# Encoder block: convolution, bidirectional delta-rule scan, squared-ReLU feed-forward, gated embedding, norms

A Trainium2 kernel in raw Bass, and a series of changes to it. Each change is traced through the code, then its result is given.

The kernel gives each engine its own program in one block and orders them by named semaphores only. Weight slabs stream by DMA through a ring of two `raw` slots; the scalar engine makes the high part, the vector engine the low part, and the tensor engine adds three products per `k` step of a tile into one of the four banks of `dense`. `tile_s` counts finished tiles, and `read_s` counts, per bank, the tiles that have been read, so that the bank may be written again. For a norm after the first the scalar engine squares into the three slots of `sq_t`, the pool engine sums them into `acc` (all but the last two in the final norm), and the tensor engine totals and spreads the result through `extra`. The last gate slab is worked in four quarters, two tiles by two token halves, so that the final norm, rounds 3 and 4, can finish one half early.

## The inputs

The reference program's inputs, by name, type and shape:

~~~text
x: float32 [1, 512, 1024]
p: float32 [1, 1, 512, 256]
g_mix: float32 [1, 1024]
w_in: float32 [1, 1024, 5648]
conv_a: float32 [1, 3, 512]
conv_qkv: float32 [1, 3, 1536]
a_log_f: float32 [1, 4]
a_log_b: float32 [1, 4]
dt_bias_f: float32 [1, 4]
dt_bias_b: float32 [1, 4]
g_dn_norm: float32 [1, 128]
w_a_out: float32 [1, 512, 1024]
w_dn_out: float32 [1, 512, 1024]
w_o: float32 [1, 1024, 1024]
g_ffn: float32 [1, 1024]
w_ff1: float32 [1, 1024, 4096]
w_ff2: float32 [1, 4096, 1024]
g_ple: float32 [1, 1024]
w_ple_gate: float32 [1, 1024, 1024]
w_ple_proj: float32 [1, 256, 1024]
g_final: float32 [1024]
~~~

## The kernel

This version passes the check below. Parts that the changes do not touch are left out, as marked.

~~~python
from contextlib import ExitStack
import numpy as np
import concourse.bass as bass
from concourse import mybir
ALU = mybir.AluOpType
ACT = mybir.ActivationFunctionType
F32 = mybir.dt.float32
F32R = mybir.dt.float32r
BF16 = mybir.dt.bfloat16
P = 128
TOK = 512
D = 1024
KD = D // P
H = 4
NC = TOK // P
LEVELS = 7
EPS = 1e-6
DIRS = 2
SLAB = 2048
UNITS = 16
S_PP = 0
S_K, S_Q, S_V = 1, 3, 5
S_BXC = 7
S_WA = 13
S_GA = 15
S_Z = 19
S_GD = 21
S_WD = 25
S_WO = 27
S_FF = 31
FF_GROUPS = 4
FF_SLABS = 8
S_PG = S_FF + FF_GROUPS * FF_SLABS
N_SLABS = S_PG + 4
RING = 2
HI_PARTS, LO_PARTS = 2, 4
SQ = 3
C_GMIX, C_GFFN, C_GPLE, C_GFIN = 0, 8, 16, 24
C_CONVA = 32
C_CONVQ = C_CONVA + 12
C_GDN = C_CONVQ + 36
C_ALOG = C_GDN + 1
C_DTB = C_ALOG + 8
C_PARITY = C_DTB + 8
C_PICK = C_PARITY + 2 * LEVELS
C_W16 = C_PICK + H * H
N_COLS = C_W16 + KD * 16
def tiles_of(s):
    if s in (S_WA, S_WA + 1, S_WD, S_WD + 1):
        return 4
    return 8 if s == S_PP else 2
def first_tile(s):
    return sum(tiles_of(r) for r in range(s))
ORDER = [c for n in range(NC // 2) for c in (n, NC - 1 - n)]
DELTA = {}
def _put(unit, *what):
    DELTA.setdefault(unit, []).append(what)
# ... lines 58 to 81 left out
def chunk_of(n, d):
    return n if d == 0 else NC - 1 - n
def pair(n, d):
    return DIRS * n + d + 1
HALF = TOK // 2
T_LAST = first_tile(N_SLABS - 1)
def chunks_of(r):
    return range(NC) if r < 3 else range(NC // 2 * (r - 3), NC // 2 * (r - 2))
def tokens_of(r):
    return slice(chunks_of(r)[0] * P, (chunks_of(r)[-1] + 1) * P)
def added(r, k):
    return sum(KD - 2 + (q in (1, 2)) for q in range(r)) + max(k, 1)
def level(i, l):
    return i * LEVELS + l + 1
def upper(i, l):
    return i * (LEVELS - 1) + l
def encoder_block(nc, x_t, p_t, stream, cols_in, masks_in, levels_in, out, ple_kept):
    with ExitStack() as ctx:
        def sb(name, shape, dt=F32):
            return ctx.enter_context(nc.sbuf_tensor(name, shape, dt))
        def sem(name):
            return ctx.enter_context(nc.semaphore(name))
# ... lines 104 to 123 left out
        KB = 256
        arena_stack = ExitStack()
        arena = arena_stack.enter_context(nc.sbuf_tensor("arena", [P, 118 * KB], F32))
        def carve(start_kb, *shape):
            flat = arena[:, start_kb * KB:start_kb * KB + int(np.prod(shape))]
            names = " ".join(f"a{i}" for i in range(len(shape)))
            sizes = {f"a{i}": shape[i] for i in range(1, len(shape))}
            return flat.rearrange(f"p ({names}) -> p {names}", **sizes) if len(shape) > 1 else flat
# ... lines 132 to 200 left out
        dense = ctx.enter_context(nc.psum_tensor("dense", [P, 4, TOK], F32))
        extra = ctx.enter_context(nc.psum_tensor("extra", [P, 4, TOK], F32))
# ... lines 203 to 208 left out
        sq_s, acc_s, sqsum_s = sem("square_made"), sem("square_added"), sem("squares_summed")
        ms_s, root_s, col_s = sem("mean_made"), sem("root_made"), sem("rstd_made")
        rbps_s, rb_s = sem("rstd_spread"), sem("rstd_copied")
        nf_s, nhi_s, nlo_s, nlp_s = (sem("norm_made"), sem("norm_hi_made"), sem("norm_lo_made"),
                                     sem("norm_lo_made_by_pool"))
        w16h_s, w16l_s, ba_s, bat_s = sem("w16_hi_made"), sem("w16_lo_made"), sem("ba_done"), sem("ba_t_copied")
        batr_s, bac_s = sem("ba_transposed"), sem("ba_copied")
        beta_s, abs_s, exp_s, aexp_s = sem("beta_made"), sem("alpha_abs"), sem("alpha_exp"), sem("a_exp")
        g_s, gsum_s, ecol_s = sem("gate_made"), sem("gate_sums"), sem("decay_columns")
        ksq_s, kroot_s, qsq_s = sem("k_sq_made"), sem("k_root"), sem("q_sq_made")
        tap_s, silu_s, qsquare_s, ss_s, tr_s = (sem("centre_tap"), sem("silu_made"), sem("q_squared"),
                                             sem("q_summed"), sem("kv_transposed"))
        ksquare_s, qrow_s, qturn_s = sem("k_squared"), sem("q_rows_copied"), sem("q_rows_turned")
        kcopy_s, vcopy_s = sem("k_tok_made"), sem("v_tok_made")
        yd_s, yh_s, yl_s = sem("y_dn_made"), sem("y_hi_made"), sem("y_lo_made")
        sigau_s, mg_s = sem("gate_a_applied"), sem("merged")
        gm_s, gb_s, dsum_s, dexp_s = sem("gates_spread"), sem("gates_b_spread"), sem("decay_sums"), sem("decay_exp")
        kk_s, qk_s, p_s = sem("kk_done"), sem("qk_done"), sem("qk_decayed")
        v_s, vm_s, xvx_s, xu_s = sem("ax_done"), sem("ax_masked"), sem("xax_done"), sem("inverse_updated")
        turn_s, xt_s, z_s, y_s = sem("inverse_turned"), sem("turned_copied"), sem("z_made"), sem("y_made")
        trix_s, triqk_s = sem("x_half_made"), sem("qk_half_made")
        sread_s, r_s, qs_s = sem("state_read"), sem("r_made"), sem("qs_added")
        xr_s, w_s, wd_s = sem("solved"), sem("w_made"), sem("w_decayed")
        in_s, ds_s, oadd_s, st_s = sem("intra_done"), sem("ds_done"), sem("o_added"), sem("state_made")
        omean_s, oroot_s, onorm_s, otr_s = (sem("o_mean"), sem("o_root"), sem("o_normed"),
                                            sem("o_transposed"))
        hp_s = sem("ple_added")
        hh_s, hf_s, hl_s = sem("hid_hi_made"), sem("hid_squared"), sem("hid_lo_made")
        ph_s, pl_s, gp_s = sem("p_hi_made"), sem("p_lo_made"), sem("ple_gate")
        spill_s, ple_in_s = sem("ple_stored"), sem("ple_landed")
        gain_s, fin_s, finp_s = sem("final_gain"), sem("final_made"), sem("final_made_by_pool")
        dv_s = sem("vector_steps")
        ac_s = sem("scalar_steps")
        FF_T0 = first_tile(S_FF)
        assert FF_T0 % 4 == 0 and FF_SLABS % RING == 0
        def bank(u):
            return dense[:, u % 4, :]
        def split_view(t, s, nk=KD):
            return t[:, s % RING, :].rearrange("p (k n) -> p k n", k=nk)
        def conv_col(i, tap):
            at = C_CONVQ + tap * 3 * H + (i + H if i < H else i - H if i < 2 * H else i)
            return cols[:, at:at + 1]
        def over_heads(m):
            return m.unsqueeze(1).broadcast_to([P, H, P])
        def heads_of(flat):
            return flat.rearrange("p (h n) -> p h n", h=H)
        def part(t, slot, q, parts):
            return t[:, slot, q * SLAB // parts:(q + 1) * SLAB // parts]
        def scan_banks(n, d):
            return (0, 1) if n > 0 and d == 0 else (2, 3)
        def slot_of(n, d):
            return d if n > 0 else 0
        def wait_read(eng, u):
            eng.wait_ge(read_s[u % 4], u // 4 + 1)
        def tile_ends(s, j):
            nk = UNITS // tiles_of(s)
            return j // nk if j % nk == nk - 1 else None
        def spread_bank(r):
            return 2 if r == 4 else 0
        block = ctx.enter_context(nc.Block())
        @block.sync
        def _(sp):
# ... lines 271 to 278 left out
            def slab_pair(i):
                for r in range(RING):
                    sp.wait_ge(lo_s, i * (RING * LO_PARTS) + LO_PARTS * (r + 1 - RING))
                    sp.dma_start(raw[:, r, :], stream[bass.ds(i * RING + r, 1)].rearrange("s p n -> p (s n)"))\
                      .then_inc(raw_s[r], 16)
            before_x = S_WD // RING + 1
            with sp.Fori(1, before_x) as i:
                slab_pair(i)
            sp.wait_ge(otr_s, H)
            sp.dma_start(h_t, x_t).then_inc(x2_in_s, 16)
            with sp.Fori(before_x, N_SLABS // RING) as i:
                slab_pair(i)
# ... lines 291 to 293 left out
            for half in range(2):
                t = slice(half * HALF, (half + 1) * HALF)
                for done, count, at, n in ((fin_s, 3, 0, 3), (finp_s, 1, 5, 1), (fin_s, 5, 3, 2), (finp_s, 3, 6, 2)):
                    sp.wait_ge(done, half * (5 if done is fin_s else 3) + count)
                    sp.dma_start(out[:, at:at + n, t], h_t[:, at:at + n, t]).then_inc(out_s, 16)
            sp.wait_ge(out_s, 16 * 8)
            sp.wait_ge(spill_s, 32)
        @block.tensor
        def _(pe):
            mm = nc.tensor.matmul
            def three(o, wh, wl, ah, al, first, last):
                mm(o, wh, ah, start=first, stop=False)
                mm(o, wh, al, start=False, stop=False)
                return mm(o, wl, ah, start=False, stop=last)
# ... lines 308 to 322 left out
            def norm_total(r, a, sq):
                alone = [] if r in (1, 2) else [KD - 1] if r == 0 else [KD - 2, KD - 1]
                pe.wait_ge(acc_s, added(min(r, 3), KD - 1 - len(alone)))
                for c in chunks_of(r):
                    ins = mm(extra[:, c, 0:1], a[:, c * P:(c + 1) * P], ones[:, 0:1], start=True, stop=not alone)
                if alone:
                    pe.wait_ge(sq_s, (r + 1) * KD if r == 0 else 4 * KD + 2 * (r - 3))
                for k in alone:
                    for c in chunks_of(r):
                        ins = mm(extra[:, c, 0:1], sq[:, k % SQ, c * P:(c + 1) * P], ones[:, 0:1],
                                 start=False, stop=k == alone[-1])
                ins.then_inc(sqsum_s, 1)
            def norm_spread(r):
                pe.wait_ge(col_s, r + 1)
                for c in chunks_of(r):
                    last = mm(extra[:, spread_bank(r), c * P:(c + 1) * P],
                              norm_t[:, 3, c:c + 1].broadcast_to([P, P]), ident, start=True, stop=True)
                last.then_inc(rbps_s, 1)
            def small_projection():
                pe.wait_ge(w16h_s, 1)
                pe.wait_ge(w16l_s, 1)
                wh = w16_hi[:].rearrange("p (k n) -> p k n", k=KD)
                wl = w16_lo[:].rearrange("p (k n) -> p k n", k=KD)
                for k in range(KD):
                    last = three(extra[0:16, 1, :], wh[:, k, :], wl[:, k, :], act_hi[:, k, :], act_lo[:, k, :],
                                 k == 0, k == KD - 1)
                last.then_inc(ba_s, 1)
            def turn_projection():
                pe.wait_ge(bat_s, 1)
                for c in range(NC):
                    last = nc.tensor.transpose(extra[:, 1, 16 * c:16 * c + 16], ba_t[0:16, c * P:(c + 1) * P],
                                               ident[0:16, 0:16])
                last.then_inc(batr_s, 1)
# ... lines 356 to 363 left out
            def square_sums(h):
                if h == 0:
                    pe.wait_ge(kcopy_s, 4)
                pe.wait_ge(qsquare_s, h + 1)
                mm(extra[0:H, 3, :], cols[:, C_PICK + H * h:C_PICK + H * (h + 1)], sq_q[:, h % 2, :],
                   start=h == 0, stop=h == H - 1).then_inc(ss_s, 1)
            def turn_squares():
                pe.wait_ge(qrow_s, 1)
                for c in range(NC):
                    last = nc.tensor.transpose(extra[:, 3, c * H:(c + 1) * H], q_rows[0:H, c * P:(c + 1) * P],
                                               ident[0:H, 0:H])
                last.then_inc(qturn_s, 1)
# ... lines 376 to 397 left out
            def heads(o, lhs, rhs):
                for h in range(H):
                    last = mm(o[:, h * P:(h + 1) * P], lhs(h), rhs(h), start=True, stop=True)
                return last
# ... lines 402 to 432 left out
            def level_xax(i, l):
                pe.wait_ge(vm_s, upper(i, l))
                pe.wait_ge(z_s, upper(i, l))
                pe.wait_ge(xt_s, level(i, l - 1))
                heads(extra[:, 1, :], lambda h: z_t[:, h, :], lambda h: ax[:, h, :]).then_inc(xvx_s, 1)
# ... lines 438 to 462 left out
            def scan_write(n, d):
# ... lines 464 to 472 left out
                if n < NC - 1:
                    pe.wait_ge(wd_s, pair(n, d))
                    heads(extra[:, b_r, :], lambda h: k_tok[:, chunk_of(n, d), h, :], lambda h: w_dec[:, d, h, :])\
                        .then_inc(ds_s, 1)
            def delta(what, *at):
                if what in ("decay", "kk", "qk", "ax", "xax", "turn", "read", "solve", "write"):
                    {"decay": decay_sums, "kk": lambda i: products(i, 0), "qk": lambda i: products(i, 1),
                     "ax": level_ax, "xax": level_xax, "turn": turn, "read": scan_read, "solve": scan_solve,
                     "write": scan_write}[what](*at)
# ... lines 482 to 492 left out
            for s in range(S_K, S_FF):
                for j in range(UNITS):
# ... lines 495 to 519 left out
                    if (s, j) == (23, 6):
                        pe.wait_ge(onorm_s, 1)
                        for h in range(H):
                            for c in range(NC):
                                last = nc.tensor.transpose(extra[:, h, c * P:(c + 1) * P], o_acc[:, c, h, :], ident)
                            last.then_inc(otr_s, 1)
            def ff_group(i, first):
                for b in range(FF_SLABS):
                    pe.wait_ge(hi_s, i * (HI_PARTS * FF_SLABS) + HI_PARTS * (S_FF + b + 1))
                    pe.wait_ge(lo_s, i * (LO_PARTS * FF_SLABS) + LO_PARTS * (S_FF + b + 1))
                    wh, wl = split_view(w_hi, S_FF + b), split_view(w_lo, S_FF + b)
                    ah, al = f_src if b < FF_SLABS // 2 else hid_src
                    for m in range(2):
                        u = 2 * b + m
                        pe.wait_ge(read_s[u % 4], i * 4 + (FF_T0 + u) // 4)
                        for k in range(KD):
                            if first and u == 0:
                                pe.wait_ge(nhi_s, 2 * KD + k + 1)
                                pe.wait_ge(nlo_s, KD // 2 + KD + k + 1)
                            if u == FF_SLABS:
                                pe.wait_ge(hh_s, i * 8 + (k + 1))
                                pe.wait_ge(hl_s, i * 8 + (k + 1))
                            last = three(bank(u), wh[:, k, m * P:(m + 1) * P], wl[:, k, m * P:(m + 1) * P],
                                         ah[:, k, :], al[:, k, :], k == 0, k == KD - 1)
                        last.then_inc(tile_s, 1)
                        if first and u == 0:
                            norm_total(1, acc, sq_t)
                        if first and u == 1:
                            norm_spread(1)
            ff_group(0, True)
            with pe.Fori(1, FF_GROUPS) as i:
                ff_group(i, False)
            for s in range(S_PG, N_SLABS - 1):
                for j in range(UNITS):
                    if s == S_PG and j < KD:
                        pe.wait_ge(nhi_s, 3 * KD + j + 1)
                        pe.wait_ge(nlo_s, KD // 2 + 2 * KD + j + 1)
                    unit(s, j, n_src)
                    if (s, j) == (S_PG, 7):
                        norm_total(2, acc, sq_t)
                    if (s, j) == (S_PG, 12):
                        norm_spread(2)
            for q in range(4):
                half, m = divmod(q, 2)
                u = T_LAST + q
                t = slice(half * HALF, (half + 1) * HALF)
                if q == 0:
                    pe.wait_ge(hi_s, HI_PARTS * N_SLABS)
                    pe.wait_ge(lo_s, LO_PARTS * N_SLABS)
                pe.wait_ge(read_s[u % 4], u // 4)
                for k in range(KD):
# ... lines 571 to 581 left out
        def _(act):
            A = nc.scalar.activation
            def split_hi(s, q):
                if q == 0:
                    act.wait_ge(raw_s[s % RING], 16 * (s // RING + 1))
                    if s >= RING:
                        act.wait_ge(tile_s, first_tile(s - RING + 1))
                A(part(w_hi, s % RING, q, HI_PARTS), part(raw, s % RING, q, HI_PARTS), ACT.Copy).then_inc(hi_s, 1)
            def square(r, k, sq, src):
                if k >= SQ:
                    act.wait_ge(acc_s, added(r, k - SQ))
                elif r > 1:
                    act.wait_ge(sqsum_s, r)
                A(sq[:, k % SQ, :], src, ACT.Square).then_inc(sq_s, 1)
            def norm_root(r):
                act.wait_ge(ms_s, r + 1)
                at = slice(chunks_of(r)[0], chunks_of(r)[-1] + 1)
                A(norm_t[:, 1, at], norm_t[:, 0, at], ACT.Sqrt).then_inc(root_s, 1)
            def norm_copy(r):
                act.wait_ge(rbps_s, r + 1)
                A(rb[:, tokens_of(r)], extra[:, spread_bank(r), tokens_of(r)], ACT.Copy).then_inc(rb_s, 1)
            def qkv_tile(i):
                u = first_tile(S_K) + i
                act.wait_ge(tile_s, u + 1)
                A(conv_t[:, i % 2, :], bank(u), ACT.Copy, scale=conv_col(i, 1)).then_inc(tap_s, 1)
                wait_read(act, u)
                to = (k_t, q_t, v_t)[i // H][:, i % H, :]
                A(to, conv_t[:, i % 2, :], ACT.Silu).then_inc(silu_s, 1)
                if H <= i < 2 * H:
                    h = i - H
                    act.wait_ge(silu_s, i + 1)
                    if h > 1:
                        act.wait_ge(ss_s, h - 1)
                    A(sq_q[:, h % 2, :], to, ACT.Square).then_inc(qsquare_s, 1)
            def delta(what, i, l=0):
                if what == "gates" and l == 1:
# ... lines 618 to 633 left out
                if what == "turn":
                    act.wait_ge(turn_s, level(i, l))
                    to = inv if l == 0 else inv_t[:, ORDER[i]]
                    A(to.rearrange("p h n -> p (h n)"), extra[:, 1, :], ACT.Copy).then_inc(xt_s, 1)
                if what == "solve":
                    n, d = i, l
# ... lines 640 to 650 left out
            def finish_tile(s, m):
# ... lines 652 to 654 left out
                elif s < S_WA and (s - S_BXC) % 3 == 0:
# ... lines 656 to 658 left out
                    elif m == 0:
                        act.wait_ge(spill_s, 32)
                    A(b_sb[:, m, :], bank(u), ACT.Copy).then_inc(read_s[u % 4], 1)
                elif s < S_WA and (s - S_BXC) % 3 == 2:
                    i = 2 * ((s - S_BXC) // 3) + m
                    wait_read(act, u)
                    A(y_hi[:, i, :], ya[:, m, :], ACT.Copy).then_inc(yh_s, 1)
                elif S_WA <= s < S_GA:
                    act.wait_ge(tile_s, u + 1)
                    if s == S_WA and m == 0:
                        act.wait_ge(yl_s, H)
                    A(mixed[:, u - first_tile(S_WA), :], bank(u), ACT.Copy).then_inc(read_s[u % 4], 1)
                elif S_GA <= s < S_Z:
                    i = u - first_tile(S_GA)
                    act.wait_ge(tile_s, u + 1)
                    if i > 0:
                        act.wait_ge(sigau_s, i)
                    A(sig_a, bank(u), ACT.Sigmoid).then_inc(read_s[u % 4], 1)
                elif S_Z <= s < S_GD:
# ... lines 678 to 684 left out
                elif S_WD <= s < S_WO:
                    i = u - first_tile(S_WD)
                    act.wait_ge(mg_s, i + 1)
                    act.wait_ge(tile_s, first_tile(S_WD))
                    A(act_hi[:, i, :], mg_f[:, i % 2, :], ACT.Copy).then_inc(nhi_s, 1)
                elif S_WO <= s < S_FF:
                    i = u - first_tile(S_WO)
# ... lines 692 to 696 left out
            for k in range(2):
                A(y_hi[:, k, :], p_in[:, k, :], ACT.Copy).then_inc(ph_s, 1)
            A(norm_t[:, 1, 0:NC], p_in[:, 0, 0:NC], ACT.Square).then_inc(ac_s, 1)
            act.wait_ge(ac_s, 1)
            A(norm_t[:, 2, 0:NC], norm_t[:, 1, 0:NC], ACT.Sqrt).then_inc(ac_s, 1)
            for q in range(HI_PARTS):
                split_hi(S_PP, q)
# ... lines 704 to 706 left out
            def keep(k):
                act.wait_ge(tile_s, k + 1)
                A(ple_out[k // 4][:, k % 4, :], bank(k), ACT.Copy).then_inc(read_s[k % 4], 1)
                if k % 4 == 3:
                    for u in range(k - 3, k + 1):
# ... lines 712 to 720 left out
            for k in range(KD):
                act.wait_ge(nf_s, k + 1)
                A(act_hi[:, k, :], n_f[:, k % 4, :], ACT.Copy).then_inc(nhi_s, 1)
                if k < 4:
                    keep(4 + k)
            act.wait_ge(cols_in_s, 16)
            A(w16_hi[:], cols[:, C_W16:C_W16 + KD * 16], ACT.Copy).then_inc(w16h_s, 1)
            for s in range(S_K, S_FF):
                for j in range(UNITS):
# ... lines 730 to 751 left out
                    if (s, j) == (3, 13):
                        act.wait_ge(ksq_s, 1)
                        A(k_cols[:, 1, :], k_cols[:, 0, :], ACT.Sqrt).then_inc(kroot_s, 1)
                    for step in DELTA.get(s * UNITS + j, ()):
                        delta(*step)
# ... lines 757 to 765 left out
                    if (s, j) == (22, 3):
                        act.wait_ge(omean_s, 1)
                        A(norm_t[:, 1, :], norm_t[:, 0, :], ACT.Sqrt).then_inc(oroot_s, 1)
                    if (s, j) == (23, 10):
                        for h in range(H):
                            act.wait_ge(yd_s, h + 1)
                            A(y_hi[:, h, :], yd_f[:, h % 2, :], ACT.Copy).then_inc(yh_s, 1)
            def ff_group(i, first, last):
                for b in range(FF_SLABS):
                    r = (S_FF + b + 1) % RING
                    act.wait_ge(raw_s[r], i * (16 * FF_SLABS // RING) + 16 * ((S_FF + b + 1) // RING + 1))
                    act.wait_ge(tile_s, i * 16 + (FF_T0 + 2 * b))
                    for q in range(HI_PARTS):
                        A(part(w_hi, r, q, HI_PARTS), part(raw, r, q, HI_PARTS), ACT.Copy).then_inc(hi_s, 1)
                    if first and b == 0:
                        norm_root(1)
                        norm_copy(1)
                    if b < FF_SLABS // 2:
                        for m in range(2):
                            u = 2 * b + m
                            act.wait_ge(read_s[u % 4], i * 4 + ((FF_T0 + u) // 4 + 1))
                            if not first:
                                act.wait_ge(tile_s, i * 16 + FF_T0)
                            A(hid_hi[:, 2 * b + m, :], relu_t[:, m, :], ACT.Square).then_inc(hh_s, 1)
                            if not first or b > 0:
                                act.wait_ge(hl_s, i * 8 + (2 * b + m - 1))
                            A(hid_f[:, m, :], relu_t[:, m, :], ACT.Square).then_inc(hf_s, 1)
                    elif last:
                        for m in range(2):
                            u = 2 * b + m
                            k = u - 8
                            act.wait_ge(read_s[u % 4], i * 4 + ((FF_T0 + u) // 4 + 1))
                            A(act_hi[:, k, :], h_t[:, k, :], ACT.Copy, scale=cols[:, C_GPLE + k:C_GPLE + k + 1])\
                                .then_inc(nhi_s, 1)
                            square(2, k, sq_t, h_t[:, k, :])
            ff_group(0, True, False)
            with act.Fori(1, FF_GROUPS - 1) as i:
                ff_group(i, False, False)
            ff_group(FF_GROUPS - 1, False, True)
            act.wait_ge(tile_s, first_tile(S_PG))
            act.wait_ge(spill_s, 32)
            act.dma_start(ple, ple_kept).then_inc(ple_in_s, 16)
            norm_root(2)
            for q in range(HI_PARTS):
                split_hi(S_PG + 1, q)
            norm_copy(2)
            for s in range(S_PG, N_SLABS - 1):
                if S_PG < s:
                    for q in range(HI_PARTS):
                        split_hi(s + 1, q)
                for m in range(2):
                    i = 2 * (s - S_PG) + m
                    wait_read(act, first_tile(s) + m)
                    A(sig_p[:, m, :], sig_p[:, m, :], ACT.Sigmoid).then_inc(gp_s, 1)
                    act.wait_ge(hp_s, i + 1)
                    square(3, i, sq_t, h_t[:, i, :])
            def gain(k, t):
                A(h_t[:, k, t], h_t[:, k, t], ACT.Copy, scale=cols[:, C_GFIN + k:C_GFIN + k + 1]).then_inc(gain_s, 1)
            act.wait_ge(sq_s, 4 * KD - 2)
            gain(5, slice(0, TOK))
            for q in range(4):
                half, m = divmod(q, 2)
                t = slice(half * HALF, (half + 1) * HALF)
                wait_read(act, T_LAST + q)
                A(sig_p[:, m, t], sig_p[:, m, t], ACT.Sigmoid).then_inc(gp_s, 1)
                act.wait_ge(hp_s, KD - 2 + q + 1)
                act.wait_ge(acc_s, added(3, KD - 2 + m - SQ))
                A(sq_t[:, (KD - 2 + m) % SQ, t], h_t[:, KD - 2 + m, t], ACT.Square).then_inc(sq_s, 1)
                if q == 1:
                    norm_root(3)
                    act.wait_ge(sq_s, 4 * KD)
                    gain(6, t)
                    gain(7, t)
            norm_copy(3)
            norm_root(4)
            act.wait_ge(sq_s, 4 * KD + 2)
            gain(6, t)
            gain(7, t)
            norm_copy(4)
        @block.vector
        def _(dve):
            V = nc.vector
            steps = [0]
            def link(ins):
                steps[0] += 1
                ins.then_inc(dv_s, 1)
                dve.wait_ge(dv_s, steps[0])
            def split_lo(s, q):
                dve.wait_ge(hi_s, HI_PARTS * s + q * HI_PARTS // LO_PARTS + 1)
                V.tensor_tensor(part(w_lo, s % RING, q, LO_PARTS), part(raw, s % RING, q, LO_PARTS),
                                part(w_hi, s % RING, q, LO_PARTS).bitcast(F32), ALU.subtract).then_inc(lo_s, 1)
            def rsqrt_steps(x, root, t, to):
                link(V.reciprocal(root, root))
                link(V.tensor_tensor(t, root, root, ALU.mult))
                link(V.scalar_tensor_tensor(t, t, -0.5, x, ALU.mult, ALU.mult))
                return V.scalar_tensor_tensor(to, t, 1.5, root, ALU.add, ALU.mult)
            def norm_rstd(r):
                dve.wait_ge(sqsum_s, r + 1)
                at = slice(chunks_of(r)[0], chunks_of(r)[-1] + 1)
                x, root, t, to = (norm_t[:, i, at] for i in range(4))
                V.tensor_scalar(x, extra[:, at, 0:1].rearrange("p c o -> p (c o)"), 1.0 / D, EPS,
                                ALU.mult, ALU.add).then_inc(ms_s, 1)
                dve.wait_ge(root_s, r + 1)
                rsqrt_steps(x, root, t, to).then_inc(col_s, 1)
            def qkv_tile(i):
                u = first_tile(S_K) + i
                dve.wait_ge(tap_s, i + 1)
                c = conv_t[:, i % 2, :]
                link(V.scalar_tensor_tensor(c[:, 1:TOK], bank(u)[:, 0:TOK - 1], conv_col(i, 0), c[:, 1:TOK],
                                            ALU.mult, ALU.add))
                V.scalar_tensor_tensor(c[:, 0:TOK - 1], bank(u)[:, 1:TOK], conv_col(i, 2), c[:, 0:TOK - 1],
                                       ALU.mult, ALU.add).then_inc(read_s[u % 4], 1)
            def merged_lo(i):
                dve.wait_ge(nhi_s, KD + i + 1)
                V.tensor_tensor(act_lo[:, i, :], mg_f[:, i % 2, :], act_hi[:, i, :].bitcast(F32), ALU.subtract)\
                    .then_inc(nlo_s, 1)
            def finish_tile(s, m):
# ... lines 883 to 909 left out
                elif S_GA <= s < S_Z:
                    i = u - first_tile(S_GA)
                    wait_read(dve, u)
                    wait_read(dve, first_tile(S_WA) + i)
                    V.tensor_tensor(mixed[:, i, :], mixed[:, i, :], sig_a, ALU.mult).then_inc(sigau_s, 1)
                elif S_WD <= s < S_WO:
                    i = u - first_tile(S_WD)
# ... lines 917 to 927 left out
                elif S_WO <= s < S_FF:
                    i = u - first_tile(S_WO)
                    dve.wait_ge(tile_s, u + 1)
                    dve.wait_ge(x2_in_s, 16)
                    V.tensor_tensor(h_t[:, i, :], h_t[:, i, :], bank(u), ALU.add).then_inc(read_s[u % 4], 1)
                    dve.wait_ge(nhi_s, 2 * KD + i + 1)
                    V.scalar_tensor_tensor(f_lo[:, i, :], h_t[:, i, :], cols[:, C_GFFN + i:C_GFFN + i + 1],
                                           f_hi[:, i, :].bitcast(F32), ALU.mult, ALU.subtract).then_inc(nlo_s, 1)
            def spread(col):
                return col.unsqueeze(2).broadcast_to([P, col.shape[1], P])
            def norm_lo(k):
                dve.wait_ge(nhi_s, k + 1)
                V.tensor_tensor(act_lo[:, k, :], n_f[:, k % 4, :], act_hi[:, k, :].bitcast(F32), ALU.subtract)\
                    .then_inc(nlo_s, 1)
            def log_decays():
# ... lines 943 to 948 left out
                link(V.tensor_tensor(gate[:], ba[:, :, 8:16], dt, ALU.add))
                V.scalar_tensor_tensor(x, al, -1.0, al, ALU.mult, ALU.max).then_inc(abs_s, 1)
                dve.wait_ge(exp_s, 1)
                link(V.tensor_scalar(r, e, 2.0, None, ALU.add))
# ... lines 953 to 1012 left out
            def turned(i, l):
                if l == 0:
                    dve.wait_ge(xt_s, level(i, 0))
                    dve.wait_ge(xu_s, level(i, 0))
                    blocks(i, 1)
            def mask_ax(i, l):
                dve.wait_ge(v_s, upper(i, l))
                V.tensor_tensor(ax, heads_of(extra[:, 0, :]), over_heads(off[l]), ALU.mult).then_inc(vm_s, 1)
# ... lines 1021 to 1063 left out
            def delta(what, *at):
                if what in ("make_k", "make_p", "turn", "ax", "xax", "read", "write"):
                    {"make_k": make_k, "make_p": make_p, "turn": turned, "ax": mask_ax, "xax": update_inverse,
                     "read": scan_read, "write": scan_write}[what](*at)
# ... lines 1068 to 1108 left out
            for s in range(S_K, S_FF):
                for j in range(UNITS):
# ... lines 1111 to 1138 left out
                    if (s, j) == (23, 10):
                        for h in range(H):
                            dve.wait_ge(otr_s, h + 1)
                            wait_read(dve, first_tile(S_Z) + h)
                            if h >= 2:
# ... lines 1144 to 1150 left out
            def ff_group(i, first, last):
                for b in range(FF_SLABS):
                    r = (S_FF + b + 1) % RING
                    for q in range(LO_PARTS):
                        dve.wait_ge(hi_s, i * (HI_PARTS * FF_SLABS)
                                    + (HI_PARTS * (S_FF + b + 1) + q * HI_PARTS // LO_PARTS + 1))
                        V.tensor_tensor(part(w_lo, r, q, LO_PARTS), part(raw, r, q, LO_PARTS),
                                        part(w_hi, r, q, LO_PARTS).bitcast(F32), ALU.subtract).then_inc(lo_s, 1)
                    if first and b == 0:
                        norm_rstd(1)
                        dve.wait_ge(rb_s, 1)
                    for m in range(2):
                        u = 2 * b + m
                        dve.wait_ge(tile_s, i * 16 + (FF_T0 + u + 1))
                        if b < FF_SLABS // 2:
                            if not first or b > 0:
                                dve.wait_ge(hf_s, i * 8 + (u - 1))
                            V.scalar_tensor_tensor(relu_t[:, m, :], bank(u), 0.0, rb, ALU.max, ALU.mult)\
                                .then_inc(read_s[u % 4], 1)
                            dve.wait_ge(hf_s, i * 8 + (u + 1))
                            V.tensor_tensor(hid_lo[:, u, :], hid_f[:, m, :], hid_hi[:, u, :].bitcast(F32), ALU.subtract)\
                                .then_inc(hl_s, 1)
                        else:
                            k = u - 8
                            V.tensor_tensor(h_t[:, k, :], h_t[:, k, :], bank(u), ALU.add).then_inc(read_s[u % 4], 1)
                            if last:
                                dve.wait_ge(nhi_s, 3 * KD + k + 1)
                                V.scalar_tensor_tensor(act_lo[:, k, :], h_t[:, k, :],
                                                       cols[:, C_GPLE + k:C_GPLE + k + 1],
                                                       act_hi[:, k, :].bitcast(F32), ALU.mult, ALU.subtract)\
                                    .then_inc(nlo_s, 1)
# ... lines 1182 to 1186 left out
            for q in range(LO_PARTS):
                split_lo(S_PG + 1, q)
            dve.wait_ge(rb_s, 2)
            dve.wait_ge(ple_in_s, 16)
            for s in range(S_PG, N_SLABS - 1):
# ... lines 1192 to 1194 left out
                for m in range(2):
                    i = 2 * (s - S_PG) + m
                    u = first_tile(s) + m
                    dve.wait_ge(tile_s, u + 1)
                    V.tensor_tensor(sig_p[:, m, :], bank(u), rb, ALU.mult).then_inc(read_s[u % 4], 1)
                    dve.wait_ge(gp_s, i + 1)
                    link(V.tensor_tensor(sig_p[:, m, :], sig_p[:, m, :], ple[:, i, :], ALU.mult))
                    V.tensor_tensor(h_t[:, i, :], h_t[:, i, :], sig_p[:, m, :], ALU.add).then_inc(hp_s, 1)
            def finish(half):
                t = slice(half * HALF, (half + 1) * HALF)
                dve.wait_ge(rb_s, 3 + half)
                for k in range(5):
                    V.scalar_tensor_tensor(h_t[:, k, t], h_t[:, k, t], cols[:, C_GFIN + k:C_GFIN + k + 1], rb[:, t],
                                           ALU.mult, ALU.mult).then_inc(fin_s, 1)
            for q in range(4):
                half, m = divmod(q, 2)
                u, k = T_LAST + q, KD - 2 + m
                t = slice(half * HALF, (half + 1) * HALF)
                dve.wait_ge(tile_s, u + 1)
                V.tensor_tensor(sig_p[:, m, t], bank(u)[:, 0:HALF], rb[:, t], ALU.mult).then_inc(read_s[u % 4], 1)
                dve.wait_ge(gp_s, KD - 2 + q + 1)
                link(V.tensor_tensor(sig_p[:, m, t], sig_p[:, m, t], ple[:, k, t], ALU.mult))
                V.tensor_tensor(h_t[:, k, t], h_t[:, k, t], sig_p[:, m, t], ALU.add).then_inc(hp_s, 1)
                if q == 1:
                    norm_rstd(3)
            finish(0)
            norm_rstd(4)
            finish(1)
        @block.gpsimd
        def _(pool):
            G = nc.gpsimd
            def delta(what, i, l=0):
                if what == "gates" and l == 0:
                    if i == 0:
                        pool.wait_ge(g_s, 1)
                    else:
                        pool.wait_ge(dsum_s, i)
                    for h in range(H):
                        last = G.tensor_scalar(gate_f[:, h, :], incl[0], gate[:, ORDER[i], h:h + 1], None, ALU.mult)
                    last.then_inc(gm_s, 1)
                if what == "turn" and l < LEVELS - 1:
                    if l == 0:
                        pool.wait_ge(xu_s, level(i, 0))
                        pool.wait_ge(p_s, i + 1)
                    else:
                        pool.wait_ge(xt_s, level(i, l))
                    G.tensor_tensor(z_t, inv_t[:, ORDER[i]], over_heads(tri[l + 1]), ALU.mult).then_inc(z_s, 1)
                if what == "tri":
                    n, d = i, l
                    slot, sign = slot_of(n, d), 1 - 2 * d
                    keep = dict(compare_op=ALU.is_ge, fill=0.0, base=0, pattern=[[0, H], [sign, P]],
                                channel_multiplier=-sign)
                    pool.wait_ge(xt_s, level(ORDER.index(chunk_of(n, d)), LEVELS - 1))
                    if (n, d) == (1, 1):
                        pool.wait_ge(xt_s, level(NC - 1, LEVELS - 1))
                    elif n > 1 or d == 1 or n == 1:
                        before = pair(0, 0) if n == 0 else pair(0, 1) if n == 1 else pair(n - 1, d)
                        pool.wait_ge(xr_s, before)
                        pool.wait_ge(in_s, before)
                    G.affine_select(out=tri_x[slot], in_=inv_t[:, chunk_of(n, d)], **keep).then_inc(trix_s, 1)
                    G.affine_select(out=tri_qk[slot], in_=qk[:, chunk_of(n, d)], **keep).then_inc(triqk_s, 1)
            for k in range(1, KD, 2):
                pool.wait_ge(nhi_s, k + 1)
                G.tensor_tensor(act_lo[:, k, :], n_f[:, k % 4, :], act_hi[:, k, :].bitcast(F32), ALU.subtract)\
                    .then_inc(nlp_s, 1)
            for at in sorted(DELTA):
                for step in DELTA[at]:
                    delta(*step)
            for i in range(KD):
                wait_read(pool, first_tile(S_WD) + i)
                pool.wait_ge(sigau_s, i + 1)
                G.tensor_tensor(mg_f[:, i % 2, :], mg_f[:, i % 2, :], mixed[:, i, :], ALU.add).then_inc(mg_s, 1)
            for r in range(1, 4):
                for k in range(1, KD - 2 * (r == 3)):
                    pool.wait_ge(sq_s, r * KD + k + 1)
                    if k > 1:
                        pool.wait_ge(acc_s, added(r, k - 1))
                    elif r > 1:
                        pool.wait_ge(sqsum_s, r)
                    G.tensor_tensor(acc, sq_t[:, 0, :] if k == 1 else acc, sq_t[:, k % SQ, :], ALU.add)\
                        .then_inc(acc_s, 1)
            for half in range(2):
                pool.wait_ge(rb_s, 3 + half)
                for k in range(5, KD):
                    pool.wait_ge(gain_s, 1 if k == 5 else k - 4 + 2 * half)
                    t = slice(half * HALF, (half + 1) * HALF)
                    G.tensor_tensor(h_t[:, k, t], h_t[:, k, t], rb[:, t], ALU.mult).then_inc(finp_s, 1)
def _slabs(w, nk, width):
    n = w.shape[1]
    return w.reshape(nk, P, n // width, width).transpose(2, 1, 0, 3).reshape(n // width, P, nk * width)
def _features(a):
    return np.ascontiguousarray(a.T.reshape(-1, P, TOK).transpose(1, 0, 2))
def _masks():
    i = np.arange(P)
    row, col = i[:, None], i[None, :]
    m = np.stack([row == col, row <= col, row >= col, row > col, row < col, row >= 0 * col], axis=1)
    same = [row >> l == col >> l for l in range(LEVELS + 1)]
    levels = [same[l + 1] & ~same[l] for l in range(LEVELS)]
    for l in range(1, LEVELS):
        levels.append(same[l] & np.where(row >> l & 1, row <= col, row >= col))
    return m.astype(np.float32), np.stack(levels, axis=1)
def kernel(**inputs):
    import ml_dtypes
    import concourse.bacc as bacc
# ... lines 1299 to 1303 left out
    gd_at = ga_at + D
    def part(at, n):
        return _slabs(w_in[:, at:at + n], KD, 256)
    bxc = [part(at + 256 * g, 256) for g in range(2) for at in (b_at, x_at, c_at)]
# ... lines 1308 to 1317 left out
    cols = np.zeros((P, N_COLS), np.float32)
    def put(at, m):
        cols[:, at:at + m.shape[1]] = m
    put(C_GMIX, a["g_mix"][0].reshape(KD, P).T)
# ... lines 1322 to 1338 left out
    args = [nc.dram_tensor(n, v.shape, mybir.dt.from_np(v.dtype), kind="ExternalInput").ap()
            for n, v in arrays.items()]
    args.append(nc.dram_tensor("out_t", (P, KD, TOK), F32, kind="ExternalOutput").ap())
    args.append(nc.dram_tensor("ple_kept", (P, KD, TOK), F32, kind="Internal").ap())
# ... lines 1343 to 1346 left out
~~~

## The check

Each version is built for the chip and then run in the instruction-level simulator with its race detector on. The run must end, and the outputs must be finite and agree with the reference within bounds. A version can fail by a data race (a PSUM bank conflict among them), a semaphore race, a deadlock, NaN or inf, wrong values, a read of memory that it has not written, or a refusal by the build. The simulator fills memory that was never written with NaN and refuses most reads of bytes that still belong to an earlier tile.

## Change 1, to the kernel above

~~~diff
--- before.py
+++ after.py
@@ -14,6 +14,7 @@
 H = 4
 NC = TOK // P
 LEVELS = 7
+D_FF = 4 * D
 EPS = 1e-6
 DIRS = 2
 SLAB = 2048
@@ -221,7 +222,7 @@
         ksquare_s, qrow_s, qturn_s = sem("k_squared"), sem("q_rows_copied"), sem("q_rows_turned")
         kcopy_s, vcopy_s = sem("k_tok_made"), sem("v_tok_made")
         yd_s, yh_s, yl_s = sem("y_dn_made"), sem("y_hi_made"), sem("y_lo_made")
-        sigau_s, mg_s = sem("gate_a_applied"), sem("merged")
+        siga_s, sigau_s, mg_s = sem("gate_a_made"), sem("gate_a_applied"), sem("merged")
         gm_s, gb_s, dsum_s, dexp_s = sem("gates_spread"), sem("gates_b_spread"), sem("decay_sums"), sem("decay_exp")
         kk_s, qk_s, p_s = sem("kk_done"), sem("qk_done"), sem("qk_decayed")
         v_s, vm_s, xvx_s, xu_s = sem("ax_done"), sem("ax_masked"), sem("xax_done"), sem("inverse_updated")
@@ -230,8 +231,8 @@
         sread_s, r_s, qs_s = sem("state_read"), sem("r_made"), sem("qs_added")
         xr_s, w_s, wd_s = sem("solved"), sem("w_made"), sem("w_decayed")
         in_s, ds_s, oadd_s, st_s = sem("intra_done"), sem("ds_done"), sem("o_added"), sem("state_made")
-        omean_s, oroot_s, onorm_s, otr_s = (sem("o_mean"), sem("o_root"), sem("o_normed"),
-                                            sem("o_transposed"))
+        osq_s, omean_s, oroot_s, onorm_s, otr_s = (sem("o_squared"), sem("o_mean"), sem("o_root"),
+                                                   sem("o_normed"), sem("o_transposed"))
         hp_s = sem("ple_added")
         hh_s, hf_s, hl_s = sem("hid_hi_made"), sem("hid_squared"), sem("hid_lo_made")
         ph_s, pl_s, gp_s = sem("p_hi_made"), sem("p_lo_made"), sem("ple_gate")
@@ -335,8 +336,8 @@
             def norm_spread(r):
                 pe.wait_ge(col_s, r + 1)
                 for c in chunks_of(r):
-                    last = mm(extra[:, spread_bank(r), c * P:(c + 1) * P],
-                              norm_t[:, 3, c:c + 1].broadcast_to([P, P]), ident, start=True, stop=True)
+                    last = mm(extra[:, spread_bank(r), c * P:(c + 1) * P], norm_t[:, 3, c:c + 1].broadcast_to([P, P]), ident,
+                              start=True, stop=True)
                 last.then_inc(rbps_s, 1)
             def small_projection():
                 pe.wait_ge(w16h_s, 1)
@@ -829,7 +830,6 @@
                 wait_read(act, T_LAST + q)
                 A(sig_p[:, m, t], sig_p[:, m, t], ACT.Sigmoid).then_inc(gp_s, 1)
                 act.wait_ge(hp_s, KD - 2 + q + 1)
-                act.wait_ge(acc_s, added(3, KD - 2 + m - SQ))
                 A(sq_t[:, (KD - 2 + m) % SQ, t], h_t[:, KD - 2 + m, t], ACT.Square).then_inc(sq_s, 1)
                 if q == 1:
                     norm_root(3)
@@ -1215,7 +1215,7 @@
                 dve.wait_ge(gp_s, KD - 2 + q + 1)
                 link(V.tensor_tensor(sig_p[:, m, t], sig_p[:, m, t], ple[:, k, t], ALU.mult))
                 V.tensor_tensor(h_t[:, k, t], h_t[:, k, t], sig_p[:, m, t], ALU.add).then_inc(hp_s, 1)
-                if q == 1:
+                if q == 2:
                     norm_rstd(3)
             finish(0)
             norm_rstd(4)
@@ -1276,11 +1276,11 @@
             for half in range(2):
                 pool.wait_ge(rb_s, 3 + half)
                 for k in range(5, KD):
-                    pool.wait_ge(gain_s, 1 if k == 5 else k - 4 + 2 * half)
+                    pool.wait_ge(gain_s, max(k - 4 + 2 * half, 1) if k > 5 else 1)
                     t = slice(half * HALF, (half + 1) * HALF)
                     G.tensor_tensor(h_t[:, k, t], h_t[:, k, t], rb[:, t], ALU.mult).then_inc(finp_s, 1)
 def _slabs(w, nk, width):
-    n = w.shape[1]
+    rows, n = w.shape
     return w.reshape(nk, P, n // width, width).transpose(2, 1, 0, 3).reshape(n // width, P, nk * width)
 def _features(a):
     return np.ascontiguousarray(a.T.reshape(-1, P, TOK).transpose(1, 0, 2))
~~~

The change moves the vector engine's `norm_rstd(3)` from `q == 1` to `q == 2`, drops the scalar engine's `acc_s` wait before the closing `Square`, rewrites a `gain_s` count and adds unused names. Two things are to be checked: whether each slot of `sq_t` has been read before that `Square` overwrites it, and whether `ms_s` and `gp_s` can each rise without first waiting for the other.

`sq_t` has three slots, chosen by `k % SQ`. In round 3 the square of k = 3 fills slot 0, and the pool engine's third addition reads it and raises `acc_s` to `added(3, 3)` = 23. The closing `Square` at `q == 0` handles k = 6 and writes slot 0 again. The last `acc_s` count the scalar engine has awaited is `added(3, 2)` = 22, in `square(3, i, ...)` for i = 5. The `hp_s` wait for 7 leads to the vector engine's quarter loop, which awaits `tile_s` and `gp_s`. `norm_total` of round 3 supplies no order, since it awaits `sq_s` 32, which counts this square. The pool's read of slot 0 and the overwrite are unordered: a data race.

The second place is a circle. At `q == 2` the vector engine awaits `gp_s` 9 before `norm_rstd(3)` raises `ms_s` to 4. The scalar engine awaits `ms_s` 4 in `norm_root(3)` at `q == 1`, ahead of the sigmoid that makes `gp_s` 9. The `Square` at `q == 0` stands before that in the scalar engine's program, so the race is met first.

Verdict: it fails with a data race.

Result: the version failed with a data race.

~~~text
RaceCondition: Single-core race (core 0)
WRITE(arena) without proper synchronization with prior op READ(arena) which is Pool instruction #90, but this WRITE is only synchronized with Pool instructions through #89.
Prior Instruction I-6764 :  PL TensorTensor wait:S[square_added]>=22 out=[dt.float32@arena_set+23040:[[30208, 128], [1, 512]]] in=[dt.float32@arena_set+23040:[[30208, 128], [1, 512]], dt.float32@arena_set+23552:[[30208, 128], [1, 512]]] op=AluOpType.add  update:S[square_added]++1
Current Instruction I-4920 : ACT Activation wait:S[ple_added]>=7 out=[dt.float32@arena_set+23552:[[30208, 128], [1, 256]]] in=[dt.float32@arena_set+19456:[[30208, 128], [1, 256]], 0, 1, 0] func=ActivationFunctionType.Square  update:S[square_made]++1
~~~

## Change 2, to the kernel above

~~~diff
--- before.py
+++ after.py
@@ -14,6 +14,7 @@
 H = 4
 NC = TOK // P
 LEVELS = 7
+D_FF = 4 * D
 EPS = 1e-6
 DIRS = 2
 SLAB = 2048
@@ -221,7 +222,7 @@
         ksquare_s, qrow_s, qturn_s = sem("k_squared"), sem("q_rows_copied"), sem("q_rows_turned")
         kcopy_s, vcopy_s = sem("k_tok_made"), sem("v_tok_made")
         yd_s, yh_s, yl_s = sem("y_dn_made"), sem("y_hi_made"), sem("y_lo_made")
-        sigau_s, mg_s = sem("gate_a_applied"), sem("merged")
+        siga_s, sigau_s, mg_s = sem("gate_a_made"), sem("gate_a_applied"), sem("merged")
         gm_s, gb_s, dsum_s, dexp_s = sem("gates_spread"), sem("gates_b_spread"), sem("decay_sums"), sem("decay_exp")
         kk_s, qk_s, p_s = sem("kk_done"), sem("qk_done"), sem("qk_decayed")
         v_s, vm_s, xvx_s, xu_s = sem("ax_done"), sem("ax_masked"), sem("xax_done"), sem("inverse_updated")
@@ -230,8 +231,8 @@
         sread_s, r_s, qs_s = sem("state_read"), sem("r_made"), sem("qs_added")
         xr_s, w_s, wd_s = sem("solved"), sem("w_made"), sem("w_decayed")
         in_s, ds_s, oadd_s, st_s = sem("intra_done"), sem("ds_done"), sem("o_added"), sem("state_made")
-        omean_s, oroot_s, onorm_s, otr_s = (sem("o_mean"), sem("o_root"), sem("o_normed"),
-                                            sem("o_transposed"))
+        osq_s, omean_s, oroot_s, onorm_s, otr_s = (sem("o_squared"), sem("o_mean"), sem("o_root"),
+                                                   sem("o_normed"), sem("o_transposed"))
         hp_s = sem("ple_added")
         hh_s, hf_s, hl_s = sem("hid_hi_made"), sem("hid_squared"), sem("hid_lo_made")
         ph_s, pl_s, gp_s = sem("p_hi_made"), sem("p_lo_made"), sem("ple_gate")
@@ -335,8 +336,8 @@
             def norm_spread(r):
                 pe.wait_ge(col_s, r + 1)
                 for c in chunks_of(r):
-                    last = mm(extra[:, spread_bank(r), c * P:(c + 1) * P],
-                              norm_t[:, 3, c:c + 1].broadcast_to([P, P]), ident, start=True, stop=True)
+                    last = mm(extra[:, spread_bank(r), c * P:(c + 1) * P], norm_t[:, 3, c:c + 1].broadcast_to([P, P]), ident,
+                              start=True, stop=True)
                 last.then_inc(rbps_s, 1)
             def small_projection():
                 pe.wait_ge(w16h_s, 1)
@@ -549,7 +550,7 @@
             ff_group(0, True)
             with pe.Fori(1, FF_GROUPS) as i:
                 ff_group(i, False)
-            for s in range(S_PG, N_SLABS - 1):
+            for s in range(S_PG, N_SLABS):
                 for j in range(UNITS):
                     if s == S_PG and j < KD:
                         pe.wait_ge(nhi_s, 3 * KD + j + 1)
@@ -1280,7 +1281,7 @@
                     t = slice(half * HALF, (half + 1) * HALF)
                     G.tensor_tensor(h_t[:, k, t], h_t[:, k, t], rb[:, t], ALU.mult).then_inc(finp_s, 1)
 def _slabs(w, nk, width):
-    n = w.shape[1]
+    rows, n = w.shape
     return w.reshape(nk, P, n // width, width).transpose(2, 1, 0, 3).reshape(n // width, P, nk * width)
 def _features(a):
     return np.ascontiguousarray(a.T.reshape(-1, P, TOK).transpose(1, 0, 2))
~~~

The change extends the tensor engine's full-width loop over the gate slabs to include the last slab, keeps the quarter loop that follows, and adds unused names and semaphores. Two things are to be checked: whether each `tile_s` count awaited for `T_LAST + q` stands for that quarter's matmuls, and whether every `bank(u)` has been read, as `read_s` counts it, before the tensor engine writes it again.

`T_LAST` is 146, and `tiles_of` gives slab 66 two tiles. The vector engine's gate loop awaits `tile_s` at `u + 1` for each tile of a slab, so a gate slab counts `tile_s` up by two. With slab 66 inside the loop, full-width tiles 146 and 147 take `tile_s` to 147 and 148 ahead of the quarters. The vector engine's wait for 147 at `q == 0` then stands for full-width tile 146, in bank 146 % 4 = 2, and not for the quarter.

Released by that tile, the vector engine reads `bank(u)[:, 0:HALF]` and raises `read_s[2]` to 37. The tensor engine's quarter writes bank 2 behind `pe.wait_ge(read_s[u % 4], u // 4)`, a count of 36, which the reads of tiles 2, 6, up to 142 already made. `lo_s` adds no order, since the vector engine's quarter loop never raises it. So the write and the read of bank 2 are unordered, and the Trainium skill's PSUM page says that the hardware does not arbitrate such a collision.

At `q == 2` the wait for 149 is off by two quarters as well, but it comes later in both programs.

Verdict: it fails with a data race.

Result: the version failed with a data race.

~~~text
PsumBankConflict: PSUM bank conflict (core 0): PE WRITE(dense) and the earlier DVE READ(dense) both use PSUM bank 2, partitions 0-31, and nothing orders them: the earlier instruction is DVE instruction #816 and engine PE is only synchronized with DVE instructions through #809. Two engines may not access one 2048-byte PSUM bank within the same 32-partition quadrant at the same time, reads included and whether or not their bytes overlap (here partitions 0-127 on DVE and 0-127 on PE): the bank is one single-ported RAM per partition and the hardware does not arbitrate. On trn2 the NEFF runs to completion and NRT reports TRAINIUM_NC_ERROR_TYPE_PSUM_COLLISION (NRT_EXEC_COMPLETED_WITH_ERR, code 1004), a colliding read can return corrupted data and a colliding Activation or DVE write is mostly dropped; measured for every pairing of a PE write, an Activation read or write and a DVE read or write in one block, clean across quadrants and across banks. Order the two with a semaphore wait, or put them on different banks. (neuron-cc's scheduler fences such pairs, in a pass concourse does not run; Tile serializes the accesses to each PSUM bank.)
[cut]
~~~

## Change 3, to the kernel above

This one passes the check and is taken as given; a later change starts from it.

~~~diff
--- before.py
+++ after.py
@@ -335,8 +335,8 @@
             def norm_spread(r):
                 pe.wait_ge(col_s, r + 1)
                 for c in chunks_of(r):
-                    last = mm(extra[:, spread_bank(r), c * P:(c + 1) * P],
-                              norm_t[:, 3, c:c + 1].broadcast_to([P, P]), ident, start=True, stop=True)
+                    last = mm(extra[:, spread_bank(r), c * P:(c + 1) * P], norm_t[:, 3, c:c + 1].broadcast_to([P, P]), ident,
+                              start=True, stop=True)
                 last.then_inc(rbps_s, 1)
             def small_projection():
                 pe.wait_ge(w16h_s, 1)
~~~

## Change 4, on top of change 3

This one passes the check and is taken as given; a later change starts from it.

~~~diff
--- before.py
+++ after.py
@@ -14,6 +14,7 @@
 H = 4
 NC = TOK // P
 LEVELS = 7
+D_FF = 4 * D
 EPS = 1e-6
 DIRS = 2
 SLAB = 2048
@@ -221,7 +222,7 @@
         ksquare_s, qrow_s, qturn_s = sem("k_squared"), sem("q_rows_copied"), sem("q_rows_turned")
         kcopy_s, vcopy_s = sem("k_tok_made"), sem("v_tok_made")
         yd_s, yh_s, yl_s = sem("y_dn_made"), sem("y_hi_made"), sem("y_lo_made")
-        sigau_s, mg_s = sem("gate_a_applied"), sem("merged")
+        siga_s, sigau_s, mg_s = sem("gate_a_made"), sem("gate_a_applied"), sem("merged")
         gm_s, gb_s, dsum_s, dexp_s = sem("gates_spread"), sem("gates_b_spread"), sem("decay_sums"), sem("decay_exp")
         kk_s, qk_s, p_s = sem("kk_done"), sem("qk_done"), sem("qk_decayed")
         v_s, vm_s, xvx_s, xu_s = sem("ax_done"), sem("ax_masked"), sem("xax_done"), sem("inverse_updated")
@@ -230,8 +231,8 @@
         sread_s, r_s, qs_s = sem("state_read"), sem("r_made"), sem("qs_added")
         xr_s, w_s, wd_s = sem("solved"), sem("w_made"), sem("w_decayed")
         in_s, ds_s, oadd_s, st_s = sem("intra_done"), sem("ds_done"), sem("o_added"), sem("state_made")
-        omean_s, oroot_s, onorm_s, otr_s = (sem("o_mean"), sem("o_root"), sem("o_normed"),
-                                            sem("o_transposed"))
+        osq_s, omean_s, oroot_s, onorm_s, otr_s = (sem("o_squared"), sem("o_mean"), sem("o_root"),
+                                                   sem("o_normed"), sem("o_transposed"))
         hp_s = sem("ple_added")
         hh_s, hf_s, hl_s = sem("hid_hi_made"), sem("hid_squared"), sem("hid_lo_made")
         ph_s, pl_s, gp_s = sem("p_hi_made"), sem("p_lo_made"), sem("ple_gate")
@@ -1276,11 +1277,11 @@
             for half in range(2):
                 pool.wait_ge(rb_s, 3 + half)
                 for k in range(5, KD):
-                    pool.wait_ge(gain_s, 1 if k == 5 else k - 4 + 2 * half)
+                    pool.wait_ge(gain_s, max(k - 4 + 2 * half, 1) if k > 5 else 1)
                     t = slice(half * HALF, (half + 1) * HALF)
                     G.tensor_tensor(h_t[:, k, t], h_t[:, k, t], rb[:, t], ALU.mult).then_inc(finp_s, 1)
 def _slabs(w, nk, width):
-    n = w.shape[1]
+    rows, n = w.shape
     return w.reshape(nk, P, n // width, width).transpose(2, 1, 0, 3).reshape(n // width, P, nk * width)
 def _features(a):
     return np.ascontiguousarray(a.T.reshape(-1, P, TOK).transpose(1, 0, 2))
~~~

## Change 5, on top of change 4

~~~diff
--- before.py
+++ after.py
@@ -1266,7 +1266,7 @@
                 pool.wait_ge(sigau_s, i + 1)
                 G.tensor_tensor(mg_f[:, i % 2, :], mg_f[:, i % 2, :], mixed[:, i, :], ALU.add).then_inc(mg_s, 1)
             for r in range(1, 4):
-                for k in range(1, KD - 2 * (r == 3)):
+                for k in range(1, KD - (r == 3)):
                     pool.wait_ge(sq_s, r * KD + k + 1)
                     if k > 1:
                         pool.wait_ge(acc_s, added(r, k - 1))
@@ -1274,12 +1274,10 @@
                         pool.wait_ge(sqsum_s, r)
                     G.tensor_tensor(acc, sq_t[:, 0, :] if k == 1 else acc, sq_t[:, k % SQ, :], ALU.add)\
                         .then_inc(acc_s, 1)
-            for half in range(2):
-                pool.wait_ge(rb_s, 3 + half)
-                for k in range(5, KD):
-                    pool.wait_ge(gain_s, max(k - 4 + 2 * half, 1) if k > 5 else 1)
-                    t = slice(half * HALF, (half + 1) * HALF)
-                    G.tensor_tensor(h_t[:, k, t], h_t[:, k, t], rb[:, t], ALU.mult).then_inc(finp_s, 1)
+            pool.wait_ge(rb_s, 3)
+            for k in range(5, KD):
+                pool.wait_ge(gain_s, k - 4)
+                G.tensor_tensor(h_t[:, k, :], h_t[:, k, :], rb, ALU.mult).then_inc(finp_s, 1)
 def _slabs(w, nk, width):
     rows, n = w.shape
     return w.reshape(nk, P, n // width, width).transpose(2, 1, 0, 3).reshape(n // width, P, nk * width)
~~~

The change has the pool engine add one more square into `acc` in the last round and replaces its two half-width closing passes over `h_t` by one full-width pass after `rb_s` reaches 3. Two things are to be checked: whether `acc` takes each square complete, exactly once and before `norm_total` reads it, and whether `finp_s` reaches every count that the sync engine awaits.

In round 3 the square of k = 6 is made in halves: `q == 0` writes columns 0 to 255 of slot 0 and takes `sq_s` to 31, and `q == 2` writes the rest and takes it to 33. The added step awaits `sq_s` 24 + 6 + 1 = 31, so its full-width read can meet the square of k = 3 in the right half. It also awaits `acc_s` at `added(3, 5)` = 25, then writes `acc`. `norm_total` of round 3 keeps `alone` = [6, 7]: it awaits the same 25 and reads `acc` in its `start=True` matmuls, ahead of its own `sq_s` wait. One count releases both, and no semaphore stands between the tensor engine's read and the pool's write: a data race on `acc`. The `alone` matmuls also count k = 6 a second time.

`finp_s` now rises three times, while the sync engine awaits 1, 3, 4 and 6, so it would stop at 4. That lies later: the closing pass awaits `rb_s` 3, which follows `rbps_s` 4, `col_s` 4 and `sqsum_s` 4, raised at the end of that same `norm_total`.

Verdict: it fails with a data race.

Result: the version failed with a data race.

~~~text
RaceCondition: Single-core race (core 0)
WRITE(arena) without proper synchronization with prior op READ(arena) which is PE instruction #3839, but this WRITE is only synchronized with PE instructions through #3790.
Prior Instruction I-3874 :  PE Matmult wait:S[square_added]>=25 out=[dt.float32@extra_set:[[2048, 128], [1, 1]]] in=[dt.float32@masks_set+640:[[768, 128], [1, 1]], dt.float32@arena_set+23040:[[30208, 128], [1, 128]]] start_tensor_calc=True stop_tensor_calc=False tile_size=(128, 128) tile_position=(0, 0) 
Current Instruction I-6777 :  PL TensorTensor wait:S[square_added]>=25 out=[dt.float32@arena_set+23040:[[30208, 128], [1, 512]]] in=[dt.float32@arena_set+23040:[[30208, 128], [1, 512]], dt.float32@arena_set+23552:[[30208, 128], [1, 512]]] op=AluOpType.add  update:S[square_added]++1
~~~

## Change 6, to the kernel above

~~~diff
--- before.py
+++ after.py
@@ -595,11 +595,10 @@
                 A(sq[:, k % SQ, :], src, ACT.Square).then_inc(sq_s, 1)
             def norm_root(r):
                 act.wait_ge(ms_s, r + 1)
-                at = slice(chunks_of(r)[0], chunks_of(r)[-1] + 1)
-                A(norm_t[:, 1, at], norm_t[:, 0, at], ACT.Sqrt).then_inc(root_s, 1)
+                A(norm_t[:, 1, 0:NC], norm_t[:, 0, 0:NC], ACT.Sqrt).then_inc(root_s, 1)
             def norm_copy(r):
                 act.wait_ge(rbps_s, r + 1)
-                A(rb[:, tokens_of(r)], extra[:, spread_bank(r), tokens_of(r)], ACT.Copy).then_inc(rb_s, 1)
+                A(rb, extra[:, 0, :], ACT.Copy).then_inc(rb_s, 1)
             def qkv_tile(i):
                 u = first_tile(S_K) + i
                 act.wait_ge(tile_s, u + 1)
@@ -809,8 +808,8 @@
             for q in range(HI_PARTS):
                 split_hi(S_PG + 1, q)
             norm_copy(2)
-            for s in range(S_PG, N_SLABS - 1):
-                if S_PG < s:
+            for s in range(S_PG, N_SLABS):
+                if S_PG < s < N_SLABS - 1:
                     for q in range(HI_PARTS):
                         split_hi(s + 1, q)
                 for m in range(2):
~~~

The change makes `norm_root` and `norm_copy` work on all columns and on bank 0 of `extra` in every round, and extends the scalar engine's gate loop to the last slab ahead of its quarter loop. Two things are to be checked: whether `norm_copy(r)` reads only values that `norm_spread(r)` wrote, and whether each `gp_s` and `sq_s` increment matches the step its waiters expect.

For r = 1 and 2 `chunks_of(r)` covers all four chunks and `spread_bank(r)` is 0, so those rounds are unchanged. `norm_spread(3)` writes only columns 0 to 255 of bank 0, and `norm_spread(4)` writes bank 2, yet `norm_copy` now takes all of bank 0. That would put foreign values in `rb`, but both calls stand behind the quarter loop.

The longer gate loop runs i = 6 and 7 at full width, taking `gp_s` to 8 and `sq_s` to 32; the square of i = 7 fills slot 1. The quarter loop writes slot 1 again at `q == 1`. The waits in between are `sq_s` 30, the `read_s` counts of tiles 146 and 147, `hp_s` 7 and 8, and `acc_s` 23 and 24. None of them includes the completion of the square of i = 7, so two writes of slot 1 are unordered: a data race.

A chip would go wrong too: `gp_s` 9 now comes from `q == 0`, so the vector engine at `q == 2` can multiply before that half's sigmoid. It gets there only after `norm_root(3)`, which follows the racing `Square`.

Verdict: it fails with a data race.

Result: the version failed with a data race.

~~~text
RaceCondition: Single-core race (core 0)
WRITE(arena) without proper synchronization with prior op WRITE(arena) which is Activation instruction #505, but this WRITE is only synchronized with Activation instructions through #504.
Prior Instruction I-4924 : ACT Activation wait:S[square_added]>=24 out=[dt.float32@arena_set+24064:[[30208, 128], [1, 512]]] in=[dt.float32@arena_set+19968:[[30208, 128], [1, 512]], 0, 1, 0] func=ActivationFunctionType.Square  update:S[square_made]++1
Current Instruction I-4936 : ACT Activation wait:S[square_added]>=24 out=[dt.float32@arena_set+24064:[[30208, 128], [1, 256]]] in=[dt.float32@arena_set+19968:[[30208, 128], [1, 256]], 0, 1, 0] func=ActivationFunctionType.Square  update:S[square_made]++1
~~~
